# A change to a kernel

A Trainium2 kernel in raw Bass. Each change is traced through the code before it is run; then its result is given, and at the end why.

## The inputs

From the reference program:

~~~python
D_MODEL = 1024
BATCH = 1
SEQ = 1024
DEPTH = 2
DEC_BATCH = 8
DEC_SEQ = 8
PAST_LEN = 8192
PAGE_SIZE = 128
N_MIXERS = 2
N_ATT_LAYERS = (DEPTH + 1) // 2
N_DN_LAYERS = DEPTH // 2
EPS = 1e-6
N_HEADS = 8
HEAD_DIM = D_MODEL // N_HEADS
N_KV_HEADS = 2
GROUP = N_HEADS // N_KV_HEADS
ATT_WIDTH = N_HEADS * HEAD_DIM
IDX_HEADS = 8
IDX_DIM = 64
TOPK_MAX = 256
Q_BLOCK = 128
ATT_SIZES = (ATT_WIDTH, N_KV_HEADS * HEAD_DIM, N_KV_HEADS * HEAD_DIM, IDX_HEADS * IDX_DIM, IDX_DIM, IDX_HEADS, ATT_WIDTH)
ATT_IN = 2 * ATT_WIDTH + 2 * N_KV_HEADS * HEAD_DIM + IDX_HEADS * IDX_DIM + IDX_DIM + IDX_HEADS
DN_HEADS = 8
DN_DK = 128
DN_DV = 128
DN_WIDTH = DN_HEADS * DN_DV
CONV_W = 4
CONV_DIM = 2 * DN_HEADS * DN_DK + DN_WIDTH
CHUNK = 64
DN_IN = CONV_DIM + DN_WIDTH + 2 * DN_HEADS
kernel_name = 'dsa_gated_deltanet_hybrid_step'
_drawn_inputs = setup_inputs
def setup_inputs(seed: int = 0) -> dict:
    key = jax.random.key(seed)
    ks = jax.random.split(key, 24)
    n_pages = PAST_LEN // PAGE_SIZE
    n_pool = (5 * DEC_BATCH * n_pages) // 4
    def nrm(k, shape, scale=1.0):
        return scale * jax.random.normal(k, shape, jnp.float32)
    page_table = jax.random.permutation(ks[7], n_pool)[: DEC_BATCH * n_pages].reshape(DEC_BATCH, n_pages).astype(jnp.int32)
    dt = jnp.exp(jax.random.uniform(ks[20], (N_DN_LAYERS, DN_HEADS), jnp.float32, np.log(1e-3), np.log(1e-1)))
    return {
        'x_prompt': nrm(ks[0], (BATCH, SEQ, D_MODEL)),
        'x_sample': nrm(ks[1], (DEC_BATCH, DEC_SEQ, D_MODEL)),
        'cache_k': nrm(ks[2], (n_pool, PAGE_SIZE, N_ATT_LAYERS, N_KV_HEADS, HEAD_DIM)),
        'cache_v': nrm(ks[3], (n_pool, PAGE_SIZE, N_ATT_LAYERS, N_KV_HEADS, HEAD_DIM)),
        'cache_idx_k': nrm(ks[4], (n_pool, PAGE_SIZE, N_ATT_LAYERS, IDX_DIM)),
        'state_dn_S': nrm(ks[5], (DEC_BATCH, N_DN_LAYERS, DN_HEADS, DN_DK, DN_DV), 0.1),
        'state_dn_conv': nrm(ks[6], (DEC_BATCH, N_DN_LAYERS, CONV_W - 1, CONV_DIM)),
        'page_table': page_table,
        'att_norm': 1.0 + nrm(ks[8], (N_ATT_LAYERS, D_MODEL), 0.05),
        'att_w_in': nrm(ks[9], (N_ATT_LAYERS, D_MODEL, ATT_IN), D_MODEL ** -0.5),
        'att_q_gain': 1.0 + nrm(ks[10], (N_ATT_LAYERS, HEAD_DIM), 0.05),
        'att_k_gain': 1.0 + nrm(ks[11], (N_ATT_LAYERS, HEAD_DIM), 0.05),
        'att_ik_gain': 1.0 + nrm(ks[12], (N_ATT_LAYERS, IDX_DIM), 0.05),
        'att_w_out': nrm(ks[13], (N_ATT_LAYERS, ATT_WIDTH, D_MODEL), ATT_WIDTH ** -0.5),
        'dn_norm': 1.0 + nrm(ks[14], (N_DN_LAYERS, D_MODEL), 0.05),
        'dn_w_in': nrm(ks[15], (N_DN_LAYERS, D_MODEL, DN_IN), D_MODEL ** -0.5),
        'dn_conv_w': nrm(ks[16], (N_DN_LAYERS, CONV_W, CONV_DIM), CONV_W ** -0.5),
        'dn_A_log': jnp.log(jax.random.uniform(ks[17], (N_DN_LAYERS, DN_HEADS), jnp.float32, 1.0, 16.0)),
        'dn_dt_bias': dt + jnp.log(-jnp.expm1(-dt)),
        'dn_o_gain': 1.0 + nrm(ks[18], (N_DN_LAYERS, DN_DV), 0.05),
        'dn_w_out': nrm(ks[19], (N_DN_LAYERS, DN_WIDTH, D_MODEL), DN_WIDTH ** -0.5),
    }
def setup_inputs(seed=0):
    import zlib
    import numpy as np
    out = dict(_drawn_inputs(seed))
    spreads = {}
    factors = {'att_q_gain': 8.0}
    for name, (base, spread) in spreads.items():
        noise = np.random.default_rng([zlib.crc32(name.encode()), seed]).standard_normal(out[name].shape)
        drawn = base * np.exp(spread * noise) if base else spread * noise
        out[name] = __import__('jax').numpy.asarray(drawn.astype(out[name].dtype))
    for name, factor in factors.items():
        out[name] = (out[name] * factor).astype(out[name].dtype)
    return out
~~~

## The kernel

This version passes the check below. Parts that the changes do not touch are left out, as marked.

~~~python
from contextlib import ExitStack
import numpy as np
import concourse.bass as bass
from concourse import mybir
F32 = mybir.dt.float32
I32 = mybir.dt.int32
U32 = mybir.dt.uint32
ALU = mybir.AluOpType
ACT = mybir.ActivationFunctionType
AX = mybir.AxisListType
P = 128
DM = 1024
KT = DM // P
SEQ = 1024
NT = SEQ // P + 1
ROWS = NT * P
DB, DS = 8, 8
# ... lines 18 to 22 left out
H, G, HD = 8, 2, 128
# ... lines 24 to 38 left out
TOPK_IN = {"index": (0, 4), "index_late": (4, 15), "sample_scores": (15, 44), "heads": (34 + 32, len(SEARCH))}
# ... lines 40 to 73 left out
def prompt_topk(keep, junk, dve, link):
# ... lines 75 to 113 left out
    def run(first, last):
        for group, k in SEARCH[first:last]:
# ... lines 116 to 170 left out
        def sb(name, shape, dt=F32):
            return ctx.enter_context(nc.sbuf_tensor(name, shape, dt))
# ... lines 173 to 509 left out
def gather_keys(pool, d, keep, k_in, first, last):
    rows = d["cache_idx_k"].rearrange("n (j r) l e -> (n j) (r l e)", r=KEYS)
    for n in range(first, last):
# ... lines 513 to 523 left out
        def sb(name, shape, dt=F32):
            return ctx.enter_context(nc.sbuf_tensor(name, shape, dt))
# ... lines 526 to 655 left out
def head_project(nc, env, between):
# ... lines 657 to 659 left out
    with ExitStack() as ctx:
        def sb(name, shape, dt=F32):
            return ctx.enter_context(nc.sbuf_tensor(name, shape, dt))
# ... lines 663 to 930 left out
        def _(dve):
            toplink = env["topk_chain"]["link"]
            topk, first = prompt_topk(keep, junk, dve, toplink), TOPK_IN["heads"][0]
# ... lines 934 to 961 left out
            for n in range(5, m):
                topk(first + n - 5, first + n - 4)
# ... lines 964 to 977 left out
def extraction(env, sem):
# ... lines 979 to 981 left out
    def run(dve, first, last):
        link = state.setdefault("link", chain(dve, sem))
        for n in range(first, last):
# ... lines 985 to 1001 left out
        def sb(name, shape, dt=F32):
            return ctx.enter_context(nc.sbuf_tensor(name, shape, dt))
# ... lines 1004 to 1304 left out
        def sb(name, shape, dt=F32):
            return ctx.enter_context(nc.sbuf_tensor(name, shape, dt))
# ... lines 1307 to 1514 left out
def conv_attend(nc, env, between):
# ... lines 1516 to 1550 left out
    with ExitStack() as ctx:
        def sb(name, shape, dt=F32):
            return ctx.enter_context(nc.sbuf_tensor(name, shape, dt))
# ... lines 1554 to 1704 left out
        def _(pe):
# ... lines 1706 to 1807 left out
            def product(i, r, dst, left, right, first, last):
                for k in range(4):
                    ins = pe.matmul(dst, left[:, k, :], right[:, k, :], start=(first and k == 0), stop=(last and k == 3), skip_group_check=True)
# ... lines 1811 to 2155 left out
def dn_sample(nc, env):
# ... lines 2157 to 2164 left out
    with ExitStack() as ctx:
        def sb(name, shape, dt=F32):
            return ctx.enter_context(nc.sbuf_tensor(name, shape, dt))
# ... lines 2168 to 2237 left out
        def _(pool):
# ... lines 2239 to 2253 left out
            for b in range(DB):
                t = slice(b * DS, (b + 1) * DS)
                for w, first in ((0, H), (1, 0)):
                    link(pool.tensor_copy(spread[:, :, b, w, t], y[:, first:first + H, t]))
# ... lines 2258 to 2409 left out
def dn_scan(nc, env):
    d, keep = env["dram"], env["keep"]
    ident, beta, g = keep["ident"], keep["beta"], keep["g"]
    HG = H // 2
    BS = 16
    with ExitStack() as ctx:
        def sb(name, shape, dt=F32):
            return ctx.enter_context(nc.sbuf_tensor(name, shape, dt))
        def sem(name):
            return new_sem(nc, env, "sc_" + name)
        wo = keep["home"][:].rearrange("p (h n) -> p h n", h=H)
        S = sb("S_p", [P, H, HD])
        Ss = [keep["w_out_s"][:].rearrange("p a (b v) -> p (a b) v", v=HD), keep["S_s"][:]]
        qkv, gz, y = ([keep[f"{k}{i}"] for i in range(2)] for k in ("qkv_t", "gz_t", "y_t"))
        sq = keep["home"][:].rearrange("p (h b m) -> p h b m", h=H, b=DB)
        tri, blk, m1c, m2c, lev, bsel, i16, b16 = (keep[k] for k in FRONT)
        gsel = sb("gsel", [P, DB, H])
        eglS = sb("eglS", [P, DB, H])
        dec = sb("decay", [P, H, P])
        qk = sb("qk_decay", [P, 2, H, P])
        A = dec
        L = sb("L", [P, 2, H, P])
        T = sb("T", [P, H, P])
        flat = T[:].rearrange("p h c -> p (h c)")
        T32, TT32 = (flat[:, 256 * a:256 * a + 256].rearrange("p (h c) -> p h c", c=32) for a in range(2))
        T64 = flat[0:64, 512:].rearrange("p (h c) -> p h c", c=64)
        LN = H * NB
        Bb = sb("blk_in", [LN, 17 * BS])
        Xb = sb("blk_inv", [LN, 17 * BS])
        XbT = sb("blk_inv_t", [LN, BS, BS])
        prod = sb("blk_prod", [LN, 512])
        Mb = sb("blk_mid", [LN, 64])
        pk = sb("blk_packed", [P, 2, H, BS])
        TT = sb("TT", [P, 2, H, P])
        Y = sb("Y", [P, H, P])
        flat = Y[:].rearrange("p h c -> p (h c)")
        Y16, Y32 = (flat[:, 256 * a:256 * a + 256].rearrange("p (h c) -> p h c", c=32) for a in range(2))
        Y64 = flat[0:64, 512:].rearrange("p (h c) -> p h c", c=64)
        bv = sb("beta_v", [P, 2, H, P])
        kd = sb("k_decay", [P, 2, H, P])
        gcl = sb("gcl", [P, 2, NT, H])
        ngc = sb("ngc", [P, NT, H])
        ex = sb("exps", [P, 3, NT, H])
        nbe = sb("nbe", [P, 2, H])
        rhs = sb("rhs", [P, H, HD])
        qs = sb("qS_s", [P, H, HD])
        u = sb("u", [P, H, HD])
        o = sb("o_t", [P, H, HD])
        sqo = rhs
        sso = sb("ss_o", [P, H])
        rso = sb("rs_o", [P, H])
        mhalf = sb("mhalf_o", [P, H])
        ogT = sb("ogT_dn", [P, H, P])
        mgc = sb("minus_gc", [P, NT, H])
        ssk = sb("ss_qk", [P, 2, 2 * H])
        rqk = sb("r_qk", [P, 2, 2 * H])
        br = sb("beta_r", [P, 2, H])
# ... lines 2467 to 2473 stand in the diff
        wo_in, qs_ok, half_ok = sem("wo_in"), sem("qs_ok"), sem("half_ok")
        front_in, q1_in, gy1_in, ss_in = (env["stores"][k] for k in ("front_in", "q1_in", "gy1_in", "ss_in"))
        in_ = [sem("in0"), sem("in1")]
        gz_in, y_in = [sem("gz_in0"), sem("gz_in1")], [sem("y_in0"), sem("y_in1")]
        fa, fb = sem("PA_filled"), sem("PB_filled")
        a_dve, a_act = sem("PA_read_dve"), sem("PA_read_act")
        b_dve, b_act = sem("PB_read_dve"), sem("PB_read_act")
        fy, y_dve = sem("PY_filled"), sem("PY_read")
        gvec_ok, ex_ok, ed_ok, L_ok, T1_ok = (sem(s) for s in ("gvec_ok", "ex_ok", "ed_ok", "L_ok", "T1_ok"))
        rn_ok, kd_ok, kraw_ok, sqk_ok = sem("rn_ok"), sem("kd_ok"), sem("kraw_ok"), sem("sqk_ok")
        dec_ok, eq_ok, rk_ok = sem("dec_ok"), sem("eq_ok"), sem("rk_ok")
        blk_out, blk_in, inv_ok, TT_ok, T_ok, diag_ok = (sem(s) for s in ("blk_out", "blk_in", "inv_ok", "TT_ok", "T_ok", "diag_ok"))
        inv_out, pk_in = [sem("inv_out0"), sem("inv_out1")], [sem("pk_in0"), sem("pk_in1")]
        sq_ok, ssr_ok, rso_ok, og_ok, kdm_ok, gsel_ok, s_zero = (
            sem(s) for s in ("sq_ok", "ssr_ok", "rso_ok", "og_ok", "kdm_ok", "gsel_ok", "s_zero"))
        st = [env["stores"][f"y2_out{u}"] for u in range(2)]
        s_out = env["stores"]["s_out"]
        dch, pch = sem("dve_chain"), sem("pool_chain")
        STEPS = (1, 2)
        EARLY = 6
        def lnum(n, l):
            return l if n == 0 else n + 2
        def strip(b):
            return slice(32 * b, 32 * b + 32)
        def inverse_done(n, r):
            return ra.turn[("dTT", 0, STEPS[-1], r) if n == 0 else ("dTT", n, 6)]
        ua, ub = [], []
        for n in range(NT):
            if n == 0:
                ua += [((what, n, r), a_dve) for what in ("kt", "qt") for r in range(2)]
                ua += [(("gc", n), a_dve), (("gs", n), a_act)]
            ua += [((what, n, r), a_dve) for what in ("R", "kk", "qk") for r in range(2)]
            ua += [(("vt", n, r), a_act) for r in range(2)]
            if n >= 2:
                ua += [(("qt", n, r), a_dve) for r in range(2)]
            if n == 0:
                ua += [(("L1", n, r), a_dve) for r in range(2)]
                ua += [((what, 1, r), a_dve) for what in ("kt", "qt") for r in range(2)]
            if n == 0:
                for l in STEPS:
                    ua += [(("Y", n, l, r), a_act) for r in range(2)]
                    for r in range(2):
                        ua.append((("dTT", n, l, r), a_dve))
                        if l < STEPS[-1]:
                            ua.append((("dT", n, l, r), a_dve))
            else:
                for l in (4, 5):
                    ua += [(("Y", n, l), a_act), (("dTT", n, l), a_dve), (("dT", n, l), a_dve)]
                if n + 1 < NT:
                    ua.append((("kt", n + 1, 0), a_dve))
                ua += [(("Y", n, 6), a_act)]
                if n + 1 < NT:
                    ua.append((("kt", n + 1, 1), a_dve))
                ua += [(("dTT", n, 6), a_dve)]
            if n == 0:
# ... lines 2529 to 2554 left out
        def in_turn(norm_in, prep, values, first, level, write, base, read_state, read_more, solve, tail, output):
# ... lines 2556 to 2558 left out
            first(0)
# ... lines 2560 to 2562 left out
            for n in range(NT):
                more = n + 1 < NT
                if more:
# ... lines 2566 to 2568 left out
                if more:
# ... lines 2570 to 2572 left out
                if more:
# ... lines 2574 to 2576 left out
                tail(n, more)
# ... lines 2578 to 2581 left out
        def write_blocks(eng, n, first, last):
            for b in range(first, last):
# ... lines 2584 to 2637 left out
        def _(pe):
# ... lines 2639 to 2688 left out
            def first(n):
# ... lines 2690 to 2695 left out
            def level(n, l):
                p = n % 2
                for r in range(2):
                    ra.claim(pe, ("Y", n, l, r))
                    pe.wait_ge(L_ok, lnum(n, l) + 1)
                    pe.wait_ge(a_dve, ra.turn["L1", n, r] if l == 1 else ra.turn["dTT", n, l - 1, r])
                    for h in range(HG):
                        hh = HG * r + h
                        ins = pe.matmul(a4(("Y", n, l, r))[:, h, :], L[:, lnum(n, l) % 2, hh, :], TT[:, p, hh, :], start=True, stop=True)
                    ins.then_inc(fa, 1)
                for r in range(2):
                    pe.wait_ge(a_act, ra.turn["Y", n, l, r])
# ... lines 2708 to 2712 left out
                    for h in range(HG):
                        hh = HG * r + h
                        ins = pe.matmul(a4(("dTT", n, l, r))[:, h, :], T[:, hh, :], Y[:, hh, :], start=True, stop=True)
                    ins.then_inc(fa, 1)
                    if l < STEPS[-1]:
                        ra.claim(pe, ("dT", n, l, r))
                        for h in range(HG):
                            hh = HG * r + h
                            ins = pe.matmul(a4(("dT", n, l, r))[:, h, :], Y[:, hh, :], T[:, hh, :], start=True, stop=True)
                        ins.then_inc(fa, 1)
            def middle16(n):
                ra.claim(pe, ("Y", n, 4))
                pe.wait_ge(L_ok, lnum(n, 4) + 1)
                pe.wait_ge(TT_ok, n)
                out = packed(("Y", n, 4), 32)
# ... lines 2728 to 2731 left out
            def join16(n):
                pe.wait_ge(a_act, ra.turn["Y", n, 4])
# ... lines 2734 to 2746 left out
            def middle32(n):
                ra.claim(pe, ("Y", n, 5))
                pe.wait_ge(a_dve, ra.turn["dTT", n, 4])
                out = packed(("Y", n, 5), 32)
# ... lines 2751 to 2754 left out
            def join32(n):
                pe.wait_ge(a_act, ra.turn["Y", n, 5])
# ... lines 2757 to 2768 left out
            def middle64(n):
                ra.claim(pe, ("Y", n, 6))
                pe.wait_ge(diag_ok, 2 * n - 1)
                pe.wait_ge(a_dve, ra.turn["dTT", n, 5])
                out = packed(("Y", n, 6), 64)
# ... lines 2774 to 2776 left out
            def join64(n):
                pe.wait_ge(a_act, ra.turn["Y", n, 6])
                pe.wait_ge(a_dve, ra.turn["dT", n, 5])
                ra.claim(pe, ("dTT", n, 6))
                out = packed(("dTT", n, 6), 64)
                for hh in range(H):
                    ins = pe.matmul(out[0:64, hh, :], T64[:, hh, :], Y64[:, hh, :], start=True, stop=True)
                ins.then_inc(fa, 1)
            def read_state(n):
                p = n % 2
                if n == 0:
                    pe.wait_ge(ss_in, 32)
                    for r in range(2):
                        rb.claim(pe, ("XS", n, r))
                        for h in range(HG):
                            hh = HG * r + h
                            for b in range(DB):
                                ins = pe.matmul(b4(("XS", n, r))[:, h, :], sq[:, hh, b, :], state(b, hh), start=(b == 0), stop=(b == DB - 1))
                        ins.then_inc(fb, 1)
                    return
                past_state(n, "kS", 0)
                past_state(n, "qS", 0)
                past_state(n, "kS", 1)
            def read_more(n):
                if 2 <= n + 1 < NT:
                    for r in range(2):
                        turn_in(n + 1, "qt", r)
                if n == NT - 1:
                    past_state(n, "qS", 1)
            def past_state(n, what, r):
                rb.claim(pe, (what, n, r))
                if n == 1:
                    pe.wait_ge(s_zero, 1)
                else:
                    pe.wait_ge(b_dve, rb.turn["Sn", n - 1, r])
                for h in range(HG):
                    hh = HG * r + h
                    ins = pe.matmul(b4((what, n, r))[:, h, :], qkv[n % 2][:, (H if what == "kS" else 0) + hh, :], S[:, hh, :], start=True, stop=True)
                ins.then_inc(fb, 1)
            def solve(n):
                p = n % 2
                for r in range(2):
                    rb.claim(pe, ("u", n, r))
                    pe.wait_ge(b_dve, rb.turn["kS" if n >= 1 else "XS", n, r])
                    pe.wait_ge(a_dve, inverse_done(n, r))
                    if n >= 1:
                        pe.wait_ge(diag_ok, 2 * n)
                    for h in range(HG):
                        hh = HG * r + h
                        ins = pe.matmul(b4(("u", n, r))[:, h, :], TT[:, p, hh, :], rhs[:, hh, :], start=True, stop=True)
                    ins.then_inc(fb, 1)
            def sums(n):
                p = n % 2
                for r in range(2):
                    rb.claim(pe, ("oi", n, r))
                    pe.wait_ge(b_act, rb.turn["u", n, r])
                    pe.wait_ge(a_dve, ra.turn["qk", n, r])
                    for h in range(HG):
# ... lines 2835 to 2843 stand in the diff
                        for h in range(HG):
                            hh = HG * r + h
                            ins = pe.matmul(b4(("Sn", 0, b, r))[:, h, :], kdm[b % 2][:, hh, :], u[:, hh, :], start=True, stop=True)
                        ins.then_inc(fb, 1)
            def states(n, r):
                if n == 0:
                    return
                pe.wait_ge(kd_ok, n + 1)
                rb.claim(pe, ("Sn", n, r))
                for h in range(HG):
                    hh = HG * r + h
                    ins = pe.matmul(b4(("Sn", n, r))[:, h, :], kd[:, n % 2, hh, :], u[:, hh, :], start=True, stop=True)
                ins.then_inc(fb, 1)
            def turned(n):
                for r in range(2):
                    rb.claim(pe, ("oT", n, r))
                    pe.wait_ge(og_ok if r else half_ok, n + 1)
                    for h in range(HG):
                        ins = pe.transpose(b4(("oT", n, r))[:, h, :], o[:, HG * r + h, :], ident[:])
                    ins.then_inc(fb, 1)
            def output(n, r, first=0, end=H):
                if first == 0:
                    if n == 0:
                        pe.wait_ge(wo_in, 16)
                    pe.wait_ge(b_act, rb.turn["oT", n, 1])
                    if 2 * n + r >= 1:
                        pe.wait_ge(y_dve, 2 * n + r)
                for h in range(first, end):
                    ins = pe.matmul(PY[:], ogT[:, h, :], wo[:, h, r * 512:(r + 1) * 512], start=(h == 0), stop=(h == H - 1))
                if end == H:
                    ins.then_inc(fy, 1)
            def tail(n, more):
                m = n + 1
                def outputs(first, end):
                    if n >= 1:
                        output(n - 1, 1, first, end)
# ... lines 2880 to 2887 stand in the diff
                    states(n, 1)
# ... lines 2889 to 2898 stand in the diff
                    keys_in(m + 1, 0)
                middle64(m)
                if m + 1 < NT:
                    keys_in(m + 1, 1)
                turned(n)
                join64(m)
            in_turn(norm_in, prep, values, first, level, nothing, nothing, read_state, read_more, solve, tail, output)
        @block.scalar
        def _(act):
            def norm_in(n):
                for what, r in FIRST:
                    take_in(n, what, r)
            def keys_in(n, r):
                if r == 0:
                    if n == 2:
                        act.wait_ge(kdm_ok, DB)
                    if n >= 3:
                        act.wait_ge(fb, rb.filled(("Sn", n - 2, 1)))
                take_in(n, "kt", r)
            def take_in(n, what, r):
                act.wait_ge(fa, ra.filled((what, n, r)))
                v = PA[:, ra.slot((what, n, r)), :]
                if what == "kt":
                    act.copy(kd[:, n % 2, hs(r), :], a4((what, n, r))).then_inc(kraw_ok, 1)
                    act.wait_ge(kraw_ok, 2 * n + r + 1)
                act.activation(v, v, ACT.Square).then_inc(sqk_ok, 1)
            def prep(n):
                p = n % 2
                if n == 0:
                    act.wait_ge(fa, ra.filled(("gs", n)))
                    act.activation(eglS[:].rearrange("p b h -> p (b h)"), PA[:, ra.slot(("gs", n)), 0:NS], ACT.Exp).then_inc(a_act, 1)
                if n == 0:
                    act.wait_ge(gvec_ok, 1)
                    act.activation(ex[:, 0:2, :, :], gcl[:], ACT.Exp)
                    act.activation(ex[:, 2, :, :], ngc[:], ACT.Exp).then_inc(ex_ok, 1)
                    act.wait_ge(ex_ok, 1)
                for r in range(2):
                    act.wait_ge(dec_ok, 2 * n + r + 1)
                    for h in range(HG * r, HG * r + HG):
                        ins = act.activation(dec[:, h, :], dec[:, h, :], ACT.Exp, bias=gcl[:, 0, n, h:h + 1], scale=-1.0)
                    ins.then_inc(ed_ok, 1)
                for r in range(2):
                    act.wait_ge(a_dve, ra.turn["R", n, r])
                    for h in range(HG * r, HG * r + HG):
                        ins = act.activation(qk[:, p, h, :], qk[:, p, h, :], ACT.Exp, bias=mgc[:, n, h:h + 1])
                    ins.then_inc(eq_ok, 1)
                for h in range(H):
                    ins = act.mul(kd[:, p, h, :], kd[:, p, h, :], ex[:, 2, n, h:h + 1])
                ins.then_inc(kd_ok, 1)
            def values(n):
                p = n % 2
                act.wait_ge(rk_ok, n + 1)
                for r in range(2):
                    act.wait_ge(fa, ra.filled(("vt", n, r)))
                    for h in range(HG):
# ... lines 2954 to 2960 left out
            def level(n, l):
                for r in range(2):
                    act.wait_ge(fa, ra.filled(("Y", n, l, r)))
                    act.copy(Y[:, hs(r), :], a4(("Y", n, l, r))).then_inc(a_act, 1)
            def middle16(n):
                act.wait_ge(fa, ra.filled(("Y", n, 4)))
                act.copy(Y16, packed(("Y", n, 4), 32)).then_inc(a_act, 1)
            def late_blocks(n):
                act.wait_ge(a_dve, ra.turn["dTT", n, 4])
                for b in (2, 3):
                    act.copy(TT[strip(b), n % 2, :, strip(b)], TT32[strip(b), :, :])
                act.wait_ge(a_dve, ra.turn["dT", n, 4])
                for b in (0, 1):
                    ins = act.copy(T64[strip(b), :, strip(b)], T32[strip(b), :, :])
                ins.then_inc(diag_ok, 1)
            def middle32(n):
                act.wait_ge(fa, ra.filled(("Y", n, 5)))
                for c in range(2):
                    ins = act.copy(Y32[strip(2 * c), :, :], packed(("Y", n, 5), 32)[strip(2 * c), :, :])
                ins.then_inc(a_act, 1)
            def early_blocks(n):
                for b in (0, 1):
                    ins = act.copy(TT[strip(b), n % 2, :, strip(b)], TT32[strip(b), :, :])
                ins.then_inc(diag_ok, 1)
            def middle64(n):
                act.wait_ge(fa, ra.filled(("Y", n, 6)))
                act.copy(Y64, packed(("Y", n, 6), 64)[0:64, :, :]).then_inc(a_act, 1)
            def read_state(n):
                p = n % 2
                for r in range(2):
                    if n == 0:
                        act.wait_ge(b_dve, rb.turn["XS", n, r])
                        for h in range(HG * r, HG * r + HG):
                            ins = act.mul(qs[0:NS, h, :], qs[0:NS, h, :], ex[0:NS, 0, n, h:h + 1])
                        ins.then_inc(qs_ok, 1)
                        continue
                    if r == 0:
                        take_past(n, 0)
            def read_more(n):
                if 2 <= n + 1 < NT:
                    for r in range(2):
                        take_in(n + 1, "qt", r)
                if n == NT - 1:
                    take_past(n, 1)
            def take_past(n, r):
                act.wait_ge(fb, rb.filled(("qS", n, r)))
                act.wait_ge(b_dve, rb.turn["oi", n - 1, r])
                for h in range(HG):
                    hh = HG * r + h
                    ins = act.mul(qs[:, hh, :], b4(("qS", n, r))[:, h, :], ex[:, 0, n, hh:hh + 1])
                ins.then_inc(b_act, 1)
            def solve(n):
                for r in range(2):
                    act.wait_ge(fb, rb.filled(("u", n, r)))
                    act.copy(u[:, hs(r), :], b4(("u", n, r))).then_inc(b_act, 1)
            def store_inverses(n):
                act.wait_ge(inv_ok, n)
                for w, src in ((1, XbT[:].rearrange("l i c -> l (i c)")), (0, Xb[:, 0:BS * BS])):
                    act.dma_start(d["inv_d"][n - 1, w].rearrange("h (b i) c -> (h b) (i c)", b=NB), src).then_inc(inv_out[w], 16)
            def load_inverses(n):
# ... lines 3021 to 3029 stand in the diff
            def squares(n):
                act.wait_ge(b_dve, rb.turn["oi", n, 1])
                if n >= 1:
                    act.wait_ge(ssr_ok, n)
                act.activation(sqo[:], o[:], ACT.Square).then_inc(sq_ok, 1)
            def turned(n):
                for r in range(2):
                    act.wait_ge(fb, rb.filled(("oT", n, r)))
                    act.copy(ogT[:, hs(r), :], b4(("oT", n, r))).then_inc(b_act, 1)
            def tail(n, more):
# ... lines 3040 to 3057 stand in the diff
                        keys_in(m + 1, 0)
                    middle64(m)
                    if m + 1 < NT:
                        keys_in(m + 1, 1)
                turned(n)
            in_turn(norm_in, prep, values, nothing, level, write, nothing, read_state, read_more, solve, tail, nothing)
        @block.gpsimd
        def _(pool):
            link = chain(pool, pch)
            def norm_in(n):
                if n != 1:
                    key_norms(n)
                    query_norms(n)
            def key_norms(n):
                p = n % 2
                pool.wait_ge(a_dve, ra.turn["kt", n, 1])
                link(pool.tensor_scalar(ssk[:, p, H:], ssk[:, p, H:], EPS, None, ALU.add))
                link(pool.tensor_tensor(rqk[:, p, H:], ssk[:, p, H:], mhalf[:], ALU.pow))
                link(pool.tensor_tensor(br[:, p, :], beta[:, n, :], rqk[:, p, H:], ALU.mult))
                pool.tensor_tensor(brr[:, p, :], br[:, p, :], rqk[:, p, H:], ALU.mult).then_inc(rk_ok, 1)
            def query_norms(n):
                p = n % 2
                pool.wait_ge(a_dve, ra.turn["qt", n, 1])
                link(pool.tensor_scalar(ssk[:, p, 0:H], ssk[:, p, 0:H], EPS, None, ALU.add))
                link(pool.tensor_tensor(rqk[:, p, 0:H], ssk[:, p, 0:H], mhalf[:], ALU.pow))
                link(pool.tensor_scalar(rq[:, p, :], rqk[:, p, 0:H], HD ** -0.5, None, ALU.mult))
                link(pool.tensor_tensor(rqq[:, p, :], rq[:, p, :], rq[:, p, :], ALU.mult))
                pool.tensor_scalar(rqq[:, p, :], rqq[:, p, :], 1.0 / HD, None, ALU.mult).then_inc(rn_ok, 1)
            pool.wait_ge(front_in, 16 * len(FRONT))
            pool.tensor_tensor(gsel[:], g[:, 0, :].unsqueeze(1).broadcast_to([P, DB, H]), bsel[:].unsqueeze(2).broadcast_to([P, DB, H]), ALU.mult).then_inc(gsel_ok, 1)
            def prep(n):
                if n == 0:
                    pool.memset(S[:], 0.0).then_inc(s_zero, 1)
                    link(pool.memset(TT[:, 1, :, :], 0.0))
                if n >= 1:
                    pool.wait_ge(fa, ra.filled(("dTT", 0, STEPS[-1], 1) if n == 1 else ("Y", n - 1, 4)))
                pool.wait_ge(a_dve, ra.turn["kk", n, 1])
                for l in ((0, 1) if n == 0 else (4,)):
                    off_diagonal(n, l)
            def off_diagonal(n, l):
                pool.tensor_tensor(L[:, lnum(n, l) % 2, :, :], A[:], lev[:, l, :].unsqueeze(1).broadcast_to([P, H, P]), ALU.mult).then_inc(L_ok, 1)
            def level(n, l):
                if n == 0 and l == 1:
                    pool.wait_ge(fa, ra.filled(("L1", n, 1)))
                    pool.wait_ge(T1_ok, 1)
                    off_diagonal(n, 2)
                    key_norms(1)
                    query_norms(1)
            def base(n):
                if n == 1:
                    link(pool.memset(T64[0:32, :, 32:64], 0.0))
                else:
                    pool.wait_ge(fa, ra.filled(("Y", n - 1, 5)))
                    pool.wait_ge(diag_ok, 2 * (n - 1))
                pool.wait_ge(pk_in[1], 16 * n)
# ... lines 3113 to 3124 left out
            def tail(n, more):
# ... lines 3126 to 3130 left out
        def _(dve):
# ... lines 3132 to 3142 left out
            def prep(n):
# ... lines 3144 to 3151 left out
                if n >= 2:
                    dve.wait_ge(fa, ra.filled(("Y", n - 1, 6)))
# ... lines 3154 to 3172 left out
            def first(n):
# ... lines 3174 to 3193 left out
                for what, v in (("dTT", TT32), ("dT", T32)):
                    dve.wait_ge(fa, ra.filled((what, n, 4)))
                    dve.tensor_tensor(v, v, packed((what, n, 4), 32), ALU.subtract).then_inc(a_dve, 1)
            def join32(n):
                dve.wait_ge(fa, ra.filled(("dTT", n, 5)))
                for c in (1, 0):
                    ins = dve.tensor_scalar(TT[strip(2 * c), n % 2, :, strip(2 * c + 1)], packed(("dTT", n, 5), 32)[strip(2 * c), :, :], -1.0, None, ALU.mult)
                ins.then_inc(a_dve, 1)
                dve.wait_ge(fa, ra.filled(("dT", n, 5)))
                dve.tensor_scalar(T64[strip(1), :, strip(0)], packed(("dT", n, 5), 32)[strip(1), :, :], -1.0, None, ALU.mult).then_inc(a_dve, 1)
            def join64(n):
                dve.wait_ge(fa, ra.filled(("dTT", n, 6)))
                dve.tensor_scalar(TT[0:64, n % 2, :, 64:], packed(("dTT", n, 6), 64)[0:64, :, :], -1.0, None, ALU.mult).then_inc(a_dve, 1)
            def base(n):
                def pairs(t, s, row, col):
                    v = t[:].rearrange("l (p r) -> l p r", r=34 * s)
                    return v[:, :, BS * row + col:BS * row + col + BS * s].rearrange("l p (i c) -> l p i c", c=BS)[:, :, :, 0:s]
                dve.wait_ge(blk_in, 16 * n)
                link(dve.tensor_copy(Xb[:, 0:BS * BS], i16[:]))
                link(dve.tensor_scalar(pairs(Xb, 1, 1, 0)[:, :, 0, :], pairs(Bb, 1, 1, 0)[:, :, 0, :], -1.0, None, ALU.mult))
                for s in (2, 4, 8):
                    k = BS // (2 * s)
                    mid = Mb[:, 0:k * s * s].rearrange("l (p i c) -> l p i c", p=k, c=s)
                    terms = ((pairs(Bb, s, s, 0), pairs(Xb, s, 0, 0), mid, False), (pairs(Xb, s, s, s), mid, pairs(Xb, s, s, 0), True))
                    for left, right, out, minus in terms:
                        if s == 8 and minus and n >= 2:
                            output(n - 2, 0, True)
                        for q in range(k):
                            v = prod[:, q * s ** 3:(q + 1) * s ** 3].rearrange("l (i c j) -> l i c j", i=s, c=s)
                            ins = dve.tensor_tensor(v, left[:, q].unsqueeze(2).broadcast_to([LN, s, s, s]),
                                                    right[:, q].rearrange("l j c -> l c j").unsqueeze(1).broadcast_to([LN, s, s, s]), ALU.mult)
                        link(ins)
                        link(dve.tensor_reduce(out, prod[:, 0:k * s ** 3].rearrange("l (p i c j) -> l p i c j", p=k, i=s, c=s), AX.X, ALU.add, negate=minus))
                dve.tensor_copy(XbT[:], Xb[:, 0:BS * BS].rearrange("l (i c) -> l c i", c=BS)).then_inc(inv_ok, 1)
            def read_state(n):
                p = n % 2
                m = NS if n == 0 else P
                if n == 0:
                    dve.memset(rhs[NS:, :, :], 0.0)
                    link(dve.memset(qs[NS:, :, :], 0.0))
                what = "kS" if n >= 1 else "XS"
                for r in range(2):
                    dve.wait_ge(fb, rb.filled((what, n, r)))
                    dve.wait_ge(a_act, ra.turn["vt", n, r])
                    if n == 0:
                        dve.tensor_copy(qs[0:NS, hs(r), :], b4((what, n, r))[NS:, :, :])
                    for h in range(HG):
                        hh = HG * r + h
                        ins = dve.scalar_tensor_tensor(rhs[0:m, hh, :], b4((what, n, r))[0:m, h, :], nbe[0:m, p, hh:hh + 1], bv[0:m, p, hh, :], ALU.mult, ALU.add)
                    ins.then_inc(b_dve, 1)
            def sums(n):
                for r in range(2):
                    dve.wait_ge(fb, rb.filled(("oi", n, r)))
                    if n == 0:
                        dve.wait_ge(qs_ok, r + 1)
# ... lines 3249 to 3256 stand in the diff
                            hh = HG * r + h
                            ins = dve.scalar_tensor_tensor(state(b, hh), state(b, hh), eglS[:, b, hh:hh + 1], b4(("Sn", 0, b, r))[:, h, :], ALU.mult, ALU.add)
                        ins.then_inc(b_dve, 1)
            def states(n, r):
                if n == 0:
                    return
                dve.wait_ge(fb, rb.filled(("Sn", n, r)))
                for h in range(HG):
                    hh = HG * r + h
                    ins = dve.scalar_tensor_tensor(S[:, hh, :], S[:, hh, :], ex[:, 1, n, hh:hh + 1], b4(("Sn", n, r))[:, h, :], ALU.mult, ALU.add)
                ins.then_inc(b_dve, 1)
            def norm(n):
                dve.wait_ge(sq_ok, n + 1)
                if n >= 1:
                    dve.wait_ge(rso_ok, n)
                dve.tensor_reduce(sso[:], sqo[:], AX.X, ALU.add).then_inc(ssr_ok, 1)
            def gated(n, r):
                p = n % 2
                if r == 0:
                    dve.wait_ge(rso_ok, n + 1)
                    if n == 1:
                        dve.wait_ge(gy1_in, 32)
                    if n >= 2:
                        dve.wait_ge(gz_in[p], loads(n))
                for h in range(HG * r, HG * r + HG):
                    ins = dve.scalar_tensor_tensor(o[:, h, :], o[:, h, :], rso[:, h:h + 1], gz[p][:, h * HD:(h + 1) * HD], ALU.mult, ALU.mult)
                ins.then_inc(og_ok if r else half_ok, 1)
            def output(n, r, in_base=False):
                p = n % 2
                if r == 0 and n + 2 < NT and not in_base:
                    return
                if n == 1:
                    dve.wait_ge(gy1_in, 32)
                if n >= 2:
                    dve.wait_ge(y_in[p], loads(n))
                dve.wait_ge(fy, 2 * n + r + 1)
                v = y[p][:, r * 512:(r + 1) * 512]
                dve.tensor_tensor(v, v, PY[:], ALU.add).then_inc(y_dve, 1)
# ... lines 3295 to 3302 stand in the diff
                    gated(n, 0)
                    gated(n, 1)
                    states(n, 0)
# ... lines 3306 to 3315 stand in the diff
                    output(n - 1, 1)
                if m + 1 < NT:
                    sum_in(m + 1, "kt", 0)
                states(n, 1)
                if m + 1 < NT:
                    sum_in(m + 1, "kt", 1)
                join64(m)
            def read_more(n):
                if 2 <= n + 1 < NT:
                    for r in range(2):
                        sum_in(n + 1, "qt", r)
            in_turn(norm_in, prep, nothing, first, level, nothing, base, read_state, read_more, nothing, tail, output)
def constants():
    p = np.arange(P)
    b2, h, t = p // 64, (p // 8) % 8, p % 8
    c = {"c_ident": np.eye(P)}
    col = np.arange(16)
    c["c_delta16"] = (b2[:, None] == col[None] // 8) & (t[:, None] == col[None] % 8)
    c["c_new_causal"] = np.where(2 * np.arange(4)[None] + (p[:, None] >= 64) <= t[:, None], 0.0, -BIG)
    c["c_e16"] = np.arange(16)[:, None] == p[None] // 8
    c["c_causal"] = np.where(p[None] <= p[:, None], 0.0, -BIG)
    c["c_j8"] = (p % 8)[:, None]
    c["c_parity"] = (p >= 64)[:, None]
    e = np.zeros((NS, 4, P))
    for tt in range(4):
        for r in range(P):
            e[16 * tt + r // 8, tt, r] = 1
    c["c_expand_q"] = e.reshape(NS, 4 * P)
    q, hh = p // 8, p % 8
    n = np.arange(32)
    ok = (hh[:, None] // GRP == n[None] // 16) & (q[:, None] // 8 == (n[None] % 16) // 8)
    c["c_new_allowed"] = np.where(ok, 0.0, -BIG)
    i, j = p[:, None], p[None]
    same = [i // DS == j // DS, np.ones((P, P), bool)]
    def two(f):
        return np.stack([f(m) for m in same], 1).reshape(P, 2 * P)
    c["c_tri"] = two(lambda m: (i <= j) & m)
    c["c_blk"] = two(lambda m: m)
    c["c_m1"] = two(lambda m: np.where((j < i) & m, 0.0, BIG))
    c["c_m2"] = two(lambda m: np.where((i <= j) & m, 0.0, -BIG))
    c["c_lev"] = np.stack([(i // (2 << l) == j // (2 << l)) & (i % (2 << l) >= 1 << l) & (j % (2 << l) < 1 << l) for l in range(7)], 1).reshape(P, 7 * P)
    c["c_i16"] = np.tile(np.eye(16).reshape(1, 256), (NS, 1))
    c["c_b16"] = i // 16 % 2 == np.arange(32)[None] // 16
    c["c_bsel"] = i // DS == np.arange(DB)[None]
    return {k: np.ascontiguousarray(v, dtype=np.float32) for k, v in c.items()}
def build(nc, d):
    with ExitStack() as ctx:
        def sb(name, shape, dt=F32, c=ctx):
            return c.enter_context(nc.sbuf_tensor(name, shape, dt))
        keep = {"ident": sb("ident", [P, P]), "beta": sb("beta", [P, NT, H]), "g": sb("g", [P, NT, H])}
        stores = {k: ctx.enter_context(nc.semaphore(k)) for k in (
            "st0", "st1", "ik_out0", "ik_out1", "iwl_out", "pa_once", "wz_in0", "dx_in0", "dx_in1", "dss_ok", "drs_ok", "dxn_ok", "wo_s_in0", "wo_s_in1", "xs_in", "dg_in", "ws_in0", "ws_in1", "ys_done", "front_in", "q1_in", "gy1_in", "ss_in", "nbs_out", "extract", "y1_out0", "y1_out1", "z_out0", "z_out1",
            "qkv_out0", "qkv_out1", "qkv_out2", "qkv_out3", "qkv_out4", "qkv_out5", "nb_out", "y2_out0", "y2_out1", "s_out")}
        env = {"dram": d, "keep": keep, "stores": stores, "sems": []}
        late = ctx.enter_context(ExitStack())
# ... lines 3371 to 3465 left out
~~~

## The check

Each version is built for the chip and then run in the instruction-level simulator with its race detector on. The run must end, and the outputs must be finite and agree with the reference within bounds. A version can fail by a data race, a semaphore race, a deadlock, NaN or inf, wrong values, a read of memory that it has not written, or a refusal by the build. The simulator fills memory that was never written with NaN and refuses most reads of bytes that still belong to an earlier tile. The race detector takes semaphore waits and drains, with what follows from them, as order. Queue order serves between TensorE's matmuls and transposes, except in the row-tile case below; on another engine it does not order a compute instruction's write after an earlier compute instruction's read, whatever the distance. It also counts as data races, when nothing orders them, two engines on one PSUM bank and 32-partition quadrant, reads included; two matmuls from different row tiles of one tiling mode into one bank and quadrant; and two Pool instructions in which different Q7 cores both read or both write the same 16 partitions, the cores being counted from each operand's start partition. A wait on an engine's compute instruction covers its earlier compute instructions. Most reads of SBUF or PSUM bytes last written under another tensor's name are refused, padding included.

## Change 1, to the kernel above

~~~diff
--- before.py
+++ after.py
@@ -2467,7 +2467,7 @@
         brr = sb("beta_rr", [P, 2, H])
         rq = sb("r_q", [P, 2, H])
         rqq = sb("r_qq", [P, 2, H])
-        kdm = [sb("k_masked", [P, H, P]), Y]
+        kdm = [sb("k_masked", [P, H, P]), sb("k_masked2", [P, H, P])]
         PA = ctx.enter_context(nc.psum_tensor("PA", [P, 4, 512], F32))
         PB = ctx.enter_context(nc.psum_tensor("PB", [P, 3, 512], F32))
         PY = ctx.enter_context(nc.psum_tensor("PY", [P, 512], F32))
@@ -2835,9 +2835,11 @@
                         hh = HG * r + h
                         ins = pe.matmul(b4(("oi", n, r))[:, h, :], qk[:, p, hh, :], u[:, hh, :], start=True, stop=True)
                     ins.then_inc(fb, 1)
-            def sampled_states():
+            def sampled_states(n, first, end):
+                if n > 0:
+                    return
                 pe.wait_ge(kd_ok, 1)
-                for b in range(DB):
+                for b in range(first, end):
                     pe.wait_ge(kdm_ok, b + 1)
                     for r in range(2):
                         rb.claim(pe, ("Sn", 0, b, r))
@@ -2880,8 +2882,7 @@
                 outputs(0, 2)
                 sums(n)
                 outputs(2, EARLY)
-                if n == 0:
-                    sampled_states()
+                sampled_states(n, 0, 3)
                 if not more:
                     outputs(EARLY, H)
                     states(n, 0)
@@ -2889,10 +2890,13 @@
                     turned(n)
                     return
                 middle16(m)
+                sampled_states(n, 3, 5)
                 states(n, 0)
                 join16(m)
+                sampled_states(n, 5, 7)
                 states(n, 1)
                 middle32(m)
+                sampled_states(n, 7, DB)
                 outputs(EARLY, H)
                 join32(m)
                 if m + 1 < NT:
@@ -3021,9 +3025,11 @@
                 for w in (1, 0):
                     act.wait_ge(inv_out[w], 16 * n)
                     act.dma_start(pk[:, w, :, :], d["inv_d"][n - 1, w].rearrange("h p c -> p h c")).then_inc(pk_in[w], 16)
-            def sampled_keys():
+            def sampled_keys(n, first, end):
+                if n > 0:
+                    return
                 act.wait_ge(kd_ok, 1)
-                for b in range(DB):
+                for b in range(first, end):
                     if b >= 2:
                         act.wait_ge(fb, rb.filled(("Sn", 0, b - 2, 1)))
                     act.mul(kdm[b % 2][:], kd[:, 0, :, :], bsel[:, b:b + 1]).then_inc(kdm_ok, 1)
@@ -3040,18 +3046,21 @@
                 m = n + 1
                 if more:
                     store_inverses(m)
-                if n == 0:
-                    sampled_keys()
+                sampled_keys(n, 0, 3)
                 if more:
                     load_inverses(m)
                 if n == 0:
                     squares(n)
+                sampled_keys(n, 3, 5)
                 if more:
                     middle16(m)
+                sampled_keys(n, 5, 7)
                 if n >= 1:
                     squares(n)
                 if more:
                     late_blocks(m)
+                sampled_keys(n, 7, DB)
+                if more:
                     middle32(m)
                     early_blocks(m)
                     if m + 1 < NT:
@@ -3249,8 +3258,10 @@
                     else:
                         dve.wait_ge(b_act, rb.turn["qS", n, r])
                     dve.tensor_tensor(o[:, hs(r), :], b4(("oi", n, r)), qs[:, hs(r), :], ALU.add).then_inc(b_dve, 1)
-            def sampled_states():
-                for b in range(DB):
+            def sampled_states(n, first, end):
+                if n > 0:
+                    return
+                for b in range(first, end):
                     for r in range(2):
                         dve.wait_ge(fb, rb.filled(("Sn", 0, b, r)))
                         for h in range(HG):
@@ -3295,8 +3306,7 @@
             def tail(n, more):
                 m = n + 1
                 sums(n)
-                if n == 0:
-                    sampled_states()
+                sampled_states(n, 0, 3)
                 if not more:
                     output(n - 1, 1)
                     norm(n)
@@ -3306,10 +3316,13 @@
                     states(n, 1)
                     return
                 corners(m)
+                sampled_states(n, 3, 5)
                 norm(n)
                 join16(m)
+                sampled_states(n, 5, 7)
                 states(n, 0)
                 gated(n, 0)
+                sampled_states(n, 7, DB)
                 join32(m)
                 gated(n, 1)
                 if n >= 1:
~~~

### Trace

1. The diff, hunk by hunk.
 - `kdm[1]` changes from `Y` to a new SBUF tensor `k_masked2`, [128, 8, 128] F32.
 - PE `sampled_states` becomes ranged over b and returns for n > 0. It touches PB slots, `kdm_ok`, `fb`.
 - PE `tail` places the ranges 0-2, 3-4, 5-6, 7 around `middle16`, `join16`, `states`, `middle32`.
 - ACT `sampled_keys` becomes ranged. It touches `kdm`, `kd[:, 0]`, `bsel`, `fb`, `kdm_ok`.
 - ACT `tail` spreads the ranges around `load_inverses`, `squares`, `middle16`, `late_blocks`.
 - DVE `sampled_states` becomes ranged, and DVE `tail` spreads it around `corners`, `norm`, `join16`, `gated`, `join32`.

2. Space. `k_masked2` adds 8*128*4 = 4096 bytes per partition. Printed `dn_scan` tensors before the change: ten of 4096 bytes (S, dec, T, Y, rhs, qs, u, o, ogT, k_masked) are 40960; five of 8192 (qk, L, TT, bv, kd) are 40960; the small ones come to about 9728. That is 91648. The kept tensors can mostly only be inferred, among them: home 32768, qkv 2*12288, gz and y 16384, the two state buffers 32768 if they hold just 64*128 floats, FRONT about 8864, ident/beta/g 1088. That gives about 208096 for these, and 212192 after the change. The Trainium skill's SBUF page gives about 208 KiB usable, 212992 bytes. Most kept shapes stand in left-out lines, so the total cannot be settled; by this estimate the tensor fits narrowly.

3. Does the PB ring still see its order? In `tail(0)` the PE calls that claim from `rb` are `sums` (oi), Sn b = 0..7, then `turned` (oT). `states(0, r)` returns at once, `outputs` needs n >= 1, and `middle16`, `join16`, `middle32`, `join32`, `keys_in` are PA work. So the order of PB claims is the old one, and so is the PA order. The `b_dve` increments on DVE keep oi, Sn(0,0,0)..Sn(0,7,1), since `corners`, `norm`, `gated` increment other semaphores and joins increment `a_dve`. The turn numbers still match.

4. Deadlock, first range. ACT: `store_inverses(1)`, keys 0 and 1 without an `fb` wait, key 2 on Sn(0,0,1). PE: Sn b = 0 needs `kdm_ok` 1, b = 2 needs 3. PB has 3 banks, so Sn(0,1,1) needs the read of Sn(0,0,0); DVE is in its own 0-2 range. All three leave. ACT then issues `load_inverses(1)`, which `corners` and the Pool `base` need; PE `middle16(1)` waits `TT_ok` >= 1, and nothing on the way to it needs Sn b = 3.

5. Second range. ACT `squares(0)`, key 3 on Sn(0,1,1), key 4 on Sn(0,2,1): both are queued on PE before `middle16`. ACT `middle16` then waits for Y(1,4), issued by PE before Sn 3. PE Sn 3 and 4 need `kdm_ok` 4 and 5, which ACT gives before its `middle16`. Sn(0,4,1) needs the read of Sn(0,3,0), which DVE does right after `corners(1)`. No cycle.

6. Third range. DVE `norm(0)` needs `sq_ok` 1, already given. DVE `join16` needs dTT(1,4) and dT(1,4), which PE issues before Sn 5. PE `join16` needs a_act of Y(1,4), which ACT does before keys 5 and 6. Key 5 waits Sn(0,3,1), key 6 Sn(0,4,1), both before PE `join16`. Sn(0,6,1) needs the read of Sn(0,5,0), in the DVE range after `join16`.

7. Last trip. PE `middle32` needs a_dve of dTT(1,4), from DVE `join16`. Sn 7 needs `kdm_ok` 8; ACT key 7 follows `late_blocks`, which waits dT(1,4) from DVE, and waits Sn(0,5,1), issued before `middle32`. DVE `gated(0, 0)` precedes its last range and waits `rso_ok` >= 1; Pool's tail lines are left out, but `norm(0)` gave `ssr_ok` already and the old order put `gated` there too. ACT `middle32` needs Y(1,5), issued by PE before Sn 7. The sequence terminates.

8. `kdm` reuse. Key b writes `kdm[b % 2]` after `act.wait_ge(fb, rb.filled(("Sn", 0, b - 2, 1)))`, the last PE reader of that buffer. Keys 0 and 1 are first writes to their tensors. PE reads all 128 partitions and 8 heads only after `kdm_ok` b + 1, and `act.mul(kdm[b % 2][:], ...)` writes all of them, so the new name is never read unwritten.

9. Can Y now clash with interleaved work? ACT `middle16(1)` writes `Y16` while Sn 3 and 4 may run. Under the old alias odd b would read Y; now those read `k_masked2`. The other readers of Y before this write are the `level` matmuls (dTT at levels 1 and 2, dT at level 1), which precede Y(1,4) on PE, and ACT waits for that fill. Y stays fully written by the `level` copies.

10. Is `kd[:, 0]` overwritten before key 7 reads it? The writer is ACT `keys_in(2, 0)`, after `middle32`, with `act.wait_ge(kdm_ok, DB)`. DB = 8 is reached only after key 7. Closed.

11. Order lost by moving waits earlier. `corners(1)` formerly came after Sn(0,7,1), now after Sn(0,2,1). PE reads of T and TT from the level stage and `solve(0)` are earlier on PE than Sn(0,2,1), and a wait on PE covers earlier instructions. `squares(0)` writes `sqo`, that is `rhs`, after `b_dve` of oi(0,1), which follows the u matmuls that read `rhs`. `late_blocks` writes T64 after dT(1,4). Each keeps a wait of its own.

12. `u` is read by Sn through b = 7; its next writer, ACT `solve(1)`, waits for the fill of u(1, r), later on PE. The in-place `state` updates touch a different (b, hh) each, after the Sn fill; their store lies in left-out lines but the `b_dve` numbers have not moved.

13. Banks. Row-tiled matmuls of `middle16` and the joins write PA, Sn writes PB, so the new PE neighbours share no bank. DVE and ACT meet in PB only through the claims.

14. Weighing: the interleaving closes on every wait examined. The riskiest new access is the ACT write of `Y16` amid the Sn matmuls, closed by `sb("k_masked2", [P, H, P])`. What remains is the 4 KiB of SBUF, which the estimate admits narrowly. Forecast: the version passes, with a refusal for space as the main alternative.

Verdict before the run: it passes the check (chance of passing: 80 in 100).

### Result

The version passed the check. It also gave the right result on a Trainium2 chip.

## Why change 1 passed

A near version failed with a data race:

~~~text
RaceCondition: Single-core race (core 0)
WRITE(Y) without proper synchronization with prior op READ(Y) which is PE instruction #3716, but this WRITE is only synchronized with PE instructions through #3715.
Prior Instruction I-11547 :  PE Matmult wait:S[sc_PB_read_dve]>=8 out=[dt.float32@PB_set:[[1536, 128], [1, 128]]] in=[dt.float32@u_set:[[1024, 128], [1, 128]], dt.float32@Y_set:[[1024, 128], [1, 128]]] start_tensor_calc=True stop_tensor_calc=True tile_size=(128, 128) tile_position=(0, 0) 
Current Instruction I-14343 : ACT TensorCopy wait:S[sc_PA_filled]>=39 out=[dt.float32@Y_set:[[1024, 128], [1, 256]]] in=[dt.float32@PA_set+1024:[[2048, 128], [1, 256]]]  update:S[sc_PA_read_act]++1
~~~

From that version to this one:

~~~diff
--- before.py
+++ after.py
@@ -2468,5 +2468,5 @@
         rq = sb("r_q", [P, 2, H])
         rqq = sb("r_qq", [P, 2, H])
-        kdm = [sb("k_masked", [P, H, P]), Y]
+        kdm = [sb("k_masked", [P, H, P]), sb("k_masked2", [P, H, P])]
         PA = ctx.enter_context(nc.psum_tensor("PA", [P, 4, 512], F32))
         PB = ctx.enter_context(nc.psum_tensor("PB", [P, 3, 512], F32))
~~~

The tight place is ACT `middle16(1)`, `act.copy(Y16, packed(("Y", n, 4), 32))`. It waits only for the fill of `("Y", 1, 4)`. On PE, `sampled_states(n, 3, 5)` now follows `middle16(m)`, so that fill says nothing about the matmuls for b = 3.

The near version had `kdm[1]` as `Y`. Its message names a PE matmul reading `u` and `Y` into PB after `sc_PB_read_dve` >= 8: two XS reads, two oi reads and Sn b = 0 and 1 make 8, so it is likely the first matmul of Sn(0, 3, 0). The ACT write is 256 columns wide, the width of `Y16`, and is synchronized only through #3715, one instruction before the read.

`sb("k_masked2", [P, H, P])` takes odd b off `Y`, so the pair shares no bytes. The rule comes from the message: a wait on PE covers that instruction and earlier ones, not later ones.

In the kernel before the change `Y` was safe because all of `sampled_states()` stood before `middle16(m)` on PE, so the fill covered every Sn read. A second clash of the near version, not run: ACT key 5 would overwrite `Y16` after waiting only for Sn(0, 3, 1), which PE issues before `join16` reads it.

The trace in hindsight. Step 9 decided it: "Under the old alias odd b would read Y; now those read k_masked2", beside the `Y16` copy that waits for a fill issued before Sn 3. The near version's message names what fits that pair.

The recount gives 208096 bytes before and 212192 after for the tensors counted, against about 208 KiB, with most kept shapes inferred.

Step 2 rested on those unprinted shapes; the build settles that the tensor fits. Step 7 left `rso_ok` to Pool lines that are left out, steps 4 and 11 lean on the left-out body of `corners`, and step 12 on the store of the states. The run settles that these neither hang nor race in the simulator. The chip result was also right.

To carry over. When matmuls that read a shared scratch buffer move later on the TensorE queue, past the matmul whose completion gates another engine's write to that buffer, check that the wait still covers those reads or that they have a buffer of their own.
